# A change to a kernel

A Trainium2 kernel in Tile. Each change is traced through the code before it is run; then its result is given, and at the end why.

## The inputs

From the reference program:

~~~python
D_MODEL = 1024
BATCH = 1
SEQ = 512
DEPTH = 2
N_A_LAYERS = DEPTH // 2
N_B_LAYERS = DEPTH - N_A_LAYERS
N_DENSE_FFN = (DEPTH + 1) // 2
N_MOE_FFN = DEPTH // 2
S5_GROUP = 16
S5_GROUPS = D_MODEL // S5_GROUP
S5_STATE = 64
S5_DT_MIN = 1e-3
S5_DT_MAX = 1e-1
MLA_HEADS = 8
QK_NOPE = 128
QK_ROPE = 64
V_DIM = 128
Q_LORA = 256
KV_LORA = 128
ROPE_THETA = 10000.0
Q_BLOCK = 128
FFN_DIM = 2816
N_EXPERTS = 8
TOP_K = 2
EXPERT_DIM = 3584
ROUTE_BLOCK = 128
ALPHA = (2.0 * DEPTH) ** 0.25
BETA = (8.0 * DEPTH) ** -0.25
LN_EPS = 1e-5
RMS_EPS = 1e-6
kernel_name = 'yoco_s5_mla_moe_deepnorm'
~~~

The reference program's inputs, by name, type and shape:

~~~text
x: float32 [1, 512, 1024]
s5_lam_re: float32 [1, 64, 64]
s5_lam_im: float32 [1, 64, 64]
s5_log_step: float32 [1, 64]
s5_b_re: float32 [1, 64, 64, 16]
s5_b_im: float32 [1, 64, 64, 16]
s5_c_re: float32 [1, 64, 16, 64]
s5_c_im: float32 [1, 64, 16, 64]
s5_d: float32 [1, 1024]
s5_w_glu: float32 [1, 1024, 2048]
mla_q_w_a: float32 [1, 1024, 256]
mla_q_norm: float32 [1, 256]
mla_q_w_b: float32 [1, 256, 1536]
mla_o_w: float32 [1, 1024, 1024]
kv_w_a: float32 [1024, 192]
kv_norm: float32 [128]
kv_w_b: float32 [128, 2048]
ffn_w_in: float32 [1, 1024, 5632]
ffn_w_out: float32 [1, 2816, 1024]
moe_router: float32 [1, 1024, 8]
moe_w_in: float32 [1, 8, 1024, 7168]
moe_w_out: float32 [1, 8, 3584, 1024]
ln_g: float32 [2, 2, 1024]
ln_b: float32 [2, 2, 1024]
~~~

## The kernel

This version passes the check below. Parts that the changes do not touch are left out, as marked.

~~~python
import math
from contextlib import ExitStack
import concourse.bass as bass
import concourse.tile as tile
from concourse import mybir
F = mybir.dt.float32
R = mybir.dt.float32r
H = mybir.dt.float16
I32 = mybir.dt.int32
AF = mybir.ActivationFunctionType
OP = mybir.AluOpType
AX = mybir.AxisListType
D = 1024
KD = 8
SEQ = 512
TT = 4
G, NP, GC = 64, 64, 16
L = 8
NJ = SEQ // L
FFN = 2816
NF = FFN // 128
HEADS = 8
NE = 8
ED = 3584
# ... lines 25 to 32 stand in the diff
XS = 16.0
HS = 16.0
LNS = 608
RSQRT = 519526879.0
class Halves:
    def __init__(self, a, b):
        self.t = [a, b]
    def __getitem__(self, key):
        k = key[1]
        if isinstance(k, slice):
            return self.t[k.start // 4][(key[0], slice(k.start % 4, k.start % 4 + k.stop - k.start)) + key[2:]]
        return self.t[k // 4][(key[0], k % 4) + key[2:]]
class Stream:
# ... lines 46 to 49 left out
    def load(self, upto):
        while self.loaded < min(upto, len(self.chunks)):
# ... lines 52 to 58 left out
    def convert(self, upto, alloc=None, eng=None, scale=None):
        nc = self.k.nc
        eng = eng or nc.vector
        while self.split < min(upto, len(self.chunks)):
            i = self.split
            self.load(i + 1)
            n = max(c[2] for c in self.chunks[i])
            raw = self.raw.pop(i)[:, :n]
            if alloc:
                hi, lo = (t[:, :n] for t in alloc())
            else:
                w = self.k.wp.tile([128, 2, 2048], R, name="wf", tag="wf", bufs=2)
                hi, lo = w[:, 0, :n], w[:, 1, :n]
            parts = len(scale) if scale else 1
            for j in range(parts):
                c = slice(j * n // parts, (j + 1) * n // parts)
                if scale:
                    nc.scalar.activation(hi[:, c], raw[:, c], AF.Copy, scale=scale[j])
                    nc.vector.scalar_tensor_tensor(lo[:, c], raw[:, c], scale[j], hi[:, c].bitcast(F), op0=OP.mult,
                                                   op1=OP.subtract)
                else:
                    nc.scalar.activation(hi[:, c], raw[:, c], AF.Copy)
                    eng.tensor_sub(lo[:, c], raw[:, c], hi[:, c].bitcast(F))
            self.out[i] = (hi, lo)
            self.split += 1
    def get(self, i, ahead=True):
        self.convert(i + (2 if ahead else 1))
        self.load(i + 4)
        return self.out.pop(i)
class Kernel:
# ... lines 89 to 92 left out
    def pool(self, name, side, **kw):
        p = self.tc.alloc_tile_pool(name=name, bufs=1, side=side, **kw)
        self.pools.append(p)
        return p
    def close(self):
        for p in reversed(self.pools):
            if not p._released:
                p.release()
    def dump(self, name, ap):
        if name in self.dev.get("dump", {}):
            self.nc.sync.dma_start(self.dev["dump"][name], ap)
    def consts(self):
        nc = self.nc
        p = self.cp = self.pool("consts", "left")
        jp = p.tile([128, 128], I32, name="jp")
        nc.gpsimd.iota(jp, pattern=[[1, 128]], base=0, channel_multiplier=-1)
        self.ident = p.tile([128, 128], F, name="ident")
# ... lines 110 to 115 stand in the diff
        nc.vector.tensor_scalar(self.before, jp, 0.0, None, op0=OP.is_gt)
        self.ones = p.tile([128, 128], H, name="ones")
        nc.vector.memset(self.ones, 1.0)
        self.sm = self.pool("small", "left")
    def small(self, shape, name, dtype=F, bufs=4):
        return self.sm.tile(shape, dtype, name=name, tag=name, bufs=bufs)
    def rsqrt(self, v, n, mul, add):
        V = self.nc.vector
        h = self.small([128, 4], "rs_h")[:, :n]
        y = self.small([128, 4], "rs_y")[:, :n]
        t = self.small([128, 4], "rs_t")[:, :n]
        V.tensor_scalar(h, v, -0.5 * mul, -0.5 * add, op0=OP.mult, op1=OP.add)
        V.tensor_scalar(y.bitcast(I32), h.bitcast(I32), -0.5, RSQRT, op0=OP.mult, op1=OP.add)
        for _ in range(3):
# ... lines 130 to 136 left out
    def load_gb(self, layer, which):
        g = self.gbp.tile([128, 2, D], F, name="gb", tag="gb", bufs=1)
        for i, n in enumerate(("ln_g", "ln_b")):
            src = self.A[n][layer, which]
            self.nc.gpsimd.dma_start(g[:, i], bass.AP(tensor=src.tensor, offset=src.offset, ap=[[0, 128], [1, D]]))
        self.gb = g
        self.junk = self.gbp.tile([128, D], mybir.dt.bfloat16, name="junk", tag="junk", bufs=1)
    def ln(self, x, sums, cut=LNS):
        nc = self.nc
        V = nc.vector
        nm = self.small([128, 1], "ln_nm")
        if sums.shape[1] == 2:
            V.tensor_scalar(nm, sums[:, 0:1], sums[:, 1:2], -1.0 / D, op0=OP.add, op1=OP.mult)
        else:
            V.tensor_reduce(nm, sums, axis=AX.X, op=OP.add)
            V.tensor_scalar(nm, nm, -1.0 / D, None, op0=OP.mult)
        ss = self.small([128, 1], "ln_ss")
        nc.scalar.activation(self.junk, x, AF.Square, bias=nm, accum_out=ss)
        yield ss
        rs = self.rsqrt(ss, 1, 1.0 / D, 1e-5)
        nb = self.small([128, 1], "ln_nb")
        V.tensor_mul(nb, nm, rs)
        nc.scalar.activation(x, x, AF.Identity, scale=rs, bias=nb)
        yield
        g, b = self.gb[:, 0], self.gb[:, 1]
        for eng, c in ((V, slice(0, cut)), (nc.gpsimd, slice(cut, D))):
            eng.tensor_mul(x[:, c], x[:, c], g[:, c])
            eng.tensor_add(x[:, c], x[:, c], b[:, c])
        yield
    def bank(self, name="ps"):
        return self.ps.tile([128, 512], F, name=name, tag="ps", bufs=8)
    def transpose_tt(self, src, tt):
        nc = self.nc
        for hf in range(2):
# ... lines 171 to 174 left out
            pv = p.rearrange("p (k t) -> p k t", k=4)
# ... lines 176 to 178 left out
    def mm3(self, out, lh, ll, rh, rl, first, last, **kw):
        mm = self.nc.tensor.matmul
        mm(out, lh, rh, start=first, stop=False, **kw)
        mm(out, lh, rl, start=False, stop=False, **kw)
        mm(out, ll, rh, start=False, stop=last, **kw)
# ... lines 184 to 194 left out
    def glu_quarter(self, q, st, before=None):
        acc = [self.bank("glu") for _ in range(TT)]
# ... lines 197 to 205 left out
    def glu_last(self, st):
        ws = [st.get(6), st.get(7, False)]
        ln = []
        for tt in range(TT):
            acc = self.bank("glu")
# ... lines 211 to 223 left out
        first = [st.get(self.c_ffn, False)]
# ... lines 225 to 235 left out
        nc.vector.scalar_tensor_tensor(x, x, ALPHA, sg, op0=OP.mult, op1=OP.add, accum_out=self.lsum[:, tt, q:q + 1])
    def ffn_chunks(self):
        w = self.A["ffn_w_in"][0].rearrange("(k p) (v f) -> p k v f", p=128, v=2)
        c = []
        for f in range(NF):
            c.append([(w[:, :, v, f * 128:(f + 1) * 128], v * 1024, (v + 1) * 1024,
                       lambda d: d.rearrange("p (k f) -> p k f", k=KD)) for v in range(2)])
        w = self.A["ffn_w_out"][0].rearrange("(f p) d -> p f d", p=128)
        for f in range(0, NF, 2):
            c.append([(w[:, f:f + 2], 0, 2048, lambda d: d.rearrange("p (f d) -> p f d", f=2))])
        return c
    def ffn_in(self, st, first):
        for f in range(2):
            self.ffn_f(f, first[f], 0, 256)
            self.transpose_tt(self.X[:, 2 + f], 2 + f)
        for f in range(2):
            self.ffn_f(f, first[f], 256, 512)
        first.clear()
        for f in range(2, NF):
            self.ffn_f(f, st.get(self.c_ffn + f), 0, 512)
    def ffn_f(self, f, w, t0, t1):
        nc = self.nc
        wh, wl = w
        n = t1 - t0
        pg, pu = self.bank()[:, :n], self.bank()[:, :n]
        for v, p in enumerate((pg, pu)):
            for k in range(KD):
                c = slice(v * 1024 + k * 128, v * 1024 + (k + 1) * 128)
                self.mm3(p, wh[:, c], wl[:, c], self.xh[:, k, t0:t1], self.xl[:, k, t0:t1], k == 0, k == KD - 1)
        sg = self.tp.tile([128, 512], F, name="ffn_s", tag="ffn_s", bufs=2)[:, :n]
# ... lines 266 to 272 stand in the diff
        nc.vector.tensor_sub(hl, sg, hh.bitcast(F))
# ... lines 274 to 281 stand in the diff
        for c in range(nchunk - 2):
            w = st.get(self.c_ffn + NF + c)
            h = self.h.pop(c)
            for tt in range(TT):
                self.out_mms(acc[tt], h, tt, w, c == 0, False)
        w = [st.get(self.c_ffn + NF + c, c == nchunk - 2) for c in (nchunk - 2, nchunk - 1)]
        hs = [self.h.pop(c) for c in (nchunk - 2, nchunk - 1)]
        for tt in range(TT):
            for i in range(2):
                self.out_mms(acc[tt], hs[i], tt, w[i], False, i == 1)
            yield acc[tt]
    def out_mms(self, acc, a, tt, w, first, last):
        ts = slice(tt * 128, (tt + 1) * 128)
        for k in range(2):
            for hf in range(2):
                s = slice(k * D + hf * 512, k * D + (hf + 1) * 512)
                self.mm3(acc[hf], a[0][:, k, ts], a[1][:, k, ts], w[0][:, s], w[1][:, s], first and k == 0, last and k == 1)
    def residual(self, tt, acc):
        sums = self.small([128, 2], "res_s")
        for hf in range(2):
            x = self.X[:, tt, hf * 512:(hf + 1) * 512]
            self.nc.vector.scalar_tensor_tensor(x, x, ALPHA, acc[hf], op0=OP.mult, op1=OP.add,
                                                accum_out=sums[:, hf:hf + 1])
        return self.ln(self.X[:, tt], sums)
    def mla_chunks(self):
# ... lines 307 to 309 left out
        for kk in range(2):
            c.append([(wk[:, 4 * kk:4 * kk + 4], 0, 768, lambda d: d.rearrange("p (k n) -> p k n", k=4)),
                      (wq[:, 4 * kk:4 * kk + 4], 768, 1792, lambda d: d.rearrange("p (k n) -> p k n", k=4))])
        wb = self.A["mla_q_w_b"][0].rearrange("(k p) (h n) -> p k h n", p=128, n=192)
        c.append([(wb[:, k, :, 128:192], k * 512, (k + 1) * 512, lambda d: d.rearrange("p (h n) -> p h n", n=64))
                  for k in range(2)])
        c.append([(wb[:, k, :, 0:128], k * 1024, (k + 1) * 1024, lambda d: d.rearrange("p (h n) -> p h n", n=128))
                  for k in range(2)])
        w = self.A["kv_w_b"].rearrange("p (h v n) -> p h v n", h=HEADS, v=2)
        for v in range(2):
            c.append([(w[:, :, v], 0, 1024, lambda d: d.rearrange("p (h n) -> p h n", h=HEADS))])
        w = self.A["mla_o_w"][0].rearrange("(f p) d -> p f d", p=128)
        for f in range(0, HEADS, 2):
            c.append([(w[:, f:f + 2], 0, 2048, lambda d: d.rearrange("p (f d) -> p f d", f=2))])
        return c
    def mla_setup(self):
# ... lines 326 to 328 left out
        nc.sync.dma_start(self.cs, self.A["rope"].rearrange("(t p) v n -> p t v n", p=128))
        self.gq = mp.tile([128, 3], F, name="gq")
        q = self.A["mla_q_norm"]
        nc.sync.dma_start(self.gq[:, 0:2], bass.AP(tensor=q.tensor, offset=q.offset, ap=[[1, 128], [128, 2]]))
        kvn = self.A["kv_norm"]
        nc.sync.dma_start(self.gq[:, 2:3], bass.AP(tensor=kvn.tensor, offset=kvn.offset, ap=[[1, 128], [1, 1]]))
        nc.gpsimd.tensor_scalar(self.gq[:, 0:2], self.gq[:, 0:2], 1.0 / math.sqrt(192.0), None, op0=OP.mult)
# ... lines 336 to 342 stand in the diff
        p = self.bank()
        ts = slice(tt * 128, (tt + 1) * 128)
        for k in range(KD):
            for c0, c1, n, base in ((0, 192, 192, 0), (192, 448, 256, 768)):
                wh, wl = wa[k // 4]
                o = base + (k % 4) * n
                self.mm3(p[:, c0:c1], self.xh[:, k, ts], self.xl[:, k, ts], wh[:, o:o + n], wl[:, o:o + n],
                         k == 0 and c0 == 0, k == KD - 1, skip_group_check=True)
        b = tt % 2
        n4 = self.nt[:, b * 512:(b + 1) * 512]
        kr = self.nt[:, 1024 + b * 256:1024 + (b + 1) * 256].rearrange("p (i v n) -> p i v n", i=4, v=2)
        ss = self.small([128, 2], "ss")
        nc.scalar.activation(self.junk[:, :128], p[:, :128], AF.Square, scale=128.0 ** -0.5, accum_out=ss[:, 0:1])
        nc.scalar.activation(self.junk[:, :256], p[:, 192:448], AF.Square, scale=1.0 / 16.0, accum_out=ss[:, 1:2])
        nc.scalar.activation(kr[:, 0], p[:, 128:192].rearrange("p (v n) -> p v n", v=2), AF.Copy)
        rs = self.rsqrt(ss, 2, 1.0, 1e-6)
# ... lines 359 to 363 left out
        sw = bass.AP(tensor=k2.tensor, offset=k2.offset + 32, ap=[k2.ap[0], [-32, 2], [1, 32]])
# ... lines 365 to 370 left out
    def mla_a2(self, tt, n4):
# ... lines 372 to 376 left out
        pv = p.rearrange("p (k t) -> p k t", k=4)
        nc.scalar.activation(self.ch[:, :, ts], pv, AF.Copy)
        nc.vector.tensor_sub(self.cl[:, :, ts], pv, self.ch[:, :, ts].bitcast(F))
    def mla_rope_q(self, tt, w):
# ... lines 381 to 388 left out
        q4, t2 = (r[:, i * 512:(i + 1) * 512].rearrange("p (h v n) -> p h v n", h=HEADS, v=2) for i in range(2))
# ... lines 390 to 404 left out
        for hf in range(2):
# ... lines 406 to 414 left out
        for tt in range(TT):
# ... lines 416 to 465 left out
    def mla_pt(self, qb):
# ... lines 467 to 471 left out
        pv = p.rearrange("p (k t) -> p k t", k=4)[:, :qb + 1]
# ... lines 473 to 476 left out
    def mla_pv(self, h):
# ... lines 478 to 480 left out
        ph, pl = (t.rearrange("p (k t) -> p k t", k=4) for t in self.pt)
# ... lines 482 to 484 left out
        for kb in range(1, 4):
            s = slice(kb * 128, 512)
            self.mm3(p[:, s], vh[:, kb, hs], vl[:, kb, hs], ph[:, kb, s], pl[:, kb, s], False, False,
                     skip_group_check=True)
# ... lines 489 to 492 left out
    def mla(self, st):
        nc = self.nc
        c0 = self.c_mla
        X = self.X
        ln = []
        for tt, acc in enumerate(self.ffn_out(st)):
# ... lines 499 to 511 left out
        next(ln[3])
# ... lines 513 to 516 left out
        def a2(tt):
            self.mla_a2(tt, n4.pop(tt))
        a(0)
        self.transpose_tt(X[:, 2], 2)
        a(1)
        st.convert(c0 + 3, scale=[self.gq[:, k:k + 1] for k in range(2)])
        wr = st.out.pop(c0 + 2)
        a2(0)
        self.transpose_tt(X[:, 3], 3)
# ... lines 526 to 530 left out
        self.dump("x2", X)
        st.convert(c0 + 4, scale=[self.gq[:, k:k + 1] for k in range(2)])
        wq = st.out.pop(c0 + 3)
        a2(2)
        self.mla_rope_q(1, wr)
        self.mla_rope_t(0)
        a2(3)
        self.nt = None
        st.load(c0 + 6)
        def halves(low):
# ... lines 541 to 547 stand in the diff
        self.mla_rope_t(1)
        self.mla_rope_q(3, wr)
        del wr
        qk = self.mla_qk(0, wq, wk)
        self.mla_rope_t(2)
        self.xh.t[1] = self.xl.t[1] = None
        self.v = {}
        self.mla_v(0, [self.big.tile([128, 2048], R, name="v0", tag="r8", bufs=6) for _ in range(2)], wv)
        self.mla_v(1, [self.slot("v1") for _ in range(2)], wv)
        del wv
        self.mla_rope_t(3)
        self.rq = None
        self.pt = [self.slot("pt", low=True) for _ in range(2)]
        ep = self.pool("softmax", "left")
        self.e = [ep.tile([128, (qb + 1) * 128], F, name=f"e{qb}") for qb in range(TT)]
        st.load(c0 + 8)
        soft = []
        for h in range(HEADS + 1):
            if h == HEADS:
                wq = wk = qk = self.qa = self.ch = self.cl = None
            for qb in range(TT):
                if h:
                    low = self.mla_pt(qb)
                soft = [m for m in soft if next(m)]
                if h:
                    low()
                if h < HEADS:
                    soft.append(self.mla_soft(qb, self.mla_scores(h, qb, qk)))
                    next(soft[-1])
# ... lines 577 to 580 left out
                self.s5_xt(1)
            if h:
                self.mla_pv(h - 1)
            if h == 1:
                st.convert(c0 + 7)
                st.load(c0 + 9)
            if h == HEADS - 2:
                wq = wk = None
# ... lines 589 to 595 stand in the diff
        wo = [st.out.pop(c0 + 6 + i) for i in range(4)]
        self.route_setup()
        self.lg = None
        for tt in range(TT):
            if tt == 2:
                self.route_tt(0)
            if tt == 3:
                self.route_tt(1)
            acc = [self.bank() for _ in range(2)]
            for c in range(4):
                self.out_mms(acc, (self.xh[:, 2 * c:2 * c + 2], self.xl[:, 2 * c:2 * c + 2]), tt, wo[c], c == 0, c == 3)
            for _ in self.residual(tt, acc):
                pass
        wo.clear()
        self.route_tt(2)
        self.route_tt(3)
        self.dump("x3", X)
    def route_setup(self):
        nc = self.nc
        self.wr = self.mp.tile([128, KD, NE], F, name="wr")
        nc.sync.dma_start(self.wr, self.A["moe_router"][0].rearrange("(k p) e -> p k e", p=128))
        self.xfh, self.xfl = (self.slot(n, H, low=True).rearrange("p (t d) -> p t d", t=TT) for n in ("xfh", "xfl"))
        self.x3t = self.slot("x3t", F).rearrange("p (b k t) -> p b k t", b=2, k=KD)
    def route_tt(self, tt):
        nc = self.nc
        if self.lg is None:
            self.lg = self.bank("lg")
        lg = self.lg
        x = self.X[:, tt]
        xt = self.x3t[:, tt % 2]
        for hf in range(2):
# ... lines 627 to 630 left out
            pv = p.rearrange("p (k t) -> p k t", k=4)
# ... lines 632 to 639 left out
    def route(self, lg):
        nc = self.nc
        p = self.rp
        V = nc.vector
        bc = lambda a, s: a.to_broadcast(s)
# ... lines 645 to 651 left out
        s3 = [128, TT, NE]
        def t3(name):
            return p.tile(s3, F, name=name)
        def t2(name, n=TT):
            return p.tile([128, n], F, name=name)
# ... lines 657 to 662 left out
        m, oh = [], []
# ... lines 664 to 683 left out
        for tt in range(TT):
# ... lines 685 to 694 left out
        V.scalar_tensor_tensor(key, cnt, 8.0, ev, op0=OP.mult, op1=OP.subtract)
# ... lines 696 to 698 left out
        V.tensor_reduce(rk, gt, axis=AX.X, op=OP.add)
        rh = p.tile(s88, F, name="rh")
# ... lines 701 to 704 left out
        V.tensor_reduce(ordf, tmp, axis=AX.X, op=OP.add)
# ... lines 706 to 709 left out
        V.tensor_copy(pos, pp[:, :TT * NE].rearrange("p (t e) -> p t e", t=TT))
        V.scalar_tensor_tensor(pm, pos, 1.0, M, op0=OP.add, op1=OP.mult)
        self.pr = p.tile([128, TT, NE], F, name="pr")
        s4 = [128, NE, NE]
        for tt in range(TT):
            t4 = p.tile(s4, F, name="t4", tag="t4", bufs=2)
            V.tensor_mul(t4, rh, bc(pm[:, tt, None, :], s4))
            V.tensor_reduce(self.pr[:, tt], t4, axis=AX.X, op=OP.add)
        def late():
            tmp2 = p.tile(s88, F, name="tmp88b")
            V.tensor_mul(tmp2, rh, bc(cnt[:, None, :], s88))
            cr = t2("cr", NE)
            V.tensor_reduce(cr, tmp2, axis=AX.X, op=OP.add)
            V.tensor_tensor(cr, cr, self.capb[:, 0], op=OP.is_gt)
            self.over = t2("over", 1)
            V.tensor_reduce(self.over, cr, axis=AX.X, op=OP.add)
            V.tensor_mul(tmp2, rh, bc(self.capb[:, 1, :, None], s88))
            be = t2("be", NE)
            V.tensor_reduce(be, tmp2.rearrange("p r e -> p e r"), axis=AX.X, op=OP.add)
            row = t3("row")
            V.tensor_tensor(row, pos, bc(be[:, None, :], s3), op=OP.add)
            V.tensor_scalar(row, row, float(SLOTS - 1), None, op0=OP.min)
            d = t2("gd")
            V.tensor_sub(d, m[1], m[0])
            e = t2("ge")
            nc.scalar.activation(e, d, AF.Exp)
            g = [t2("g0"), t2("g1")]
# ... lines 737 to 749 stand in the diff
            self.G = t3("Gd")
# ... lines 751 to 789 stand in the diff
                nc.sync.dma_start(t.rearrange("p (k f) -> p k f", k=KD),
                                  wi[:, bass.ds(e, 1), :, part, c * CH:(c + 1) * CH].rearrange("p o k f -> p (o k) f"))
            else:
                nc.sync.dma_start(t.rearrange("p (f d) -> p f d", d=D),
                                  wo[:, bass.ds(e, 1), 2 * c:2 * c + 2].rearrange("p o f d -> p (o f) d"))
            self.mraw[i, part] = t
            self.nload += 1
    def moe_conv(self, i, part):
        nc = self.nc
        if i >= NE * NCH:
            return
        raw = self.mraw.pop((i, part))
        if part == 0:
            w = self.wp.tile([128, 2, 2, KD * CH], H, name="wi", tag="wf", bufs=2)
            w = [w[:, 0], w[:, 1]]
            w += [self.op.tile([128, 2 * D], H, name=n, tag=n, bufs=3) for n in ("woh", "wol")]
            self.mw[i] = w
        wih, wil, woh, wol = self.mw[i]
        hi, lo = (wih[:, part], wil[:, part]) if part < 2 else (woh, wol)
        nc.scalar.activation(hi, raw, AF.Copy, scale=WS)
        self.mlo.append((3 * i + part, lo, raw, hi))
    def moe_lo(self):
        if self.mlo:
            n, lo, raw, hi = self.mlo.pop(0)
            self.nc.vector.scalar_tensor_tensor(lo, raw, WS, hi, op0=OP.mult, op1=OP.subtract)
# ... lines 815 to 821 stand in the diff
        p = self.gbank()
        for v in range(2):
            for k in range(KD):
                s = slice(k * CH + ft * 128, k * CH + (ft + 1) * 128)
                self.mm3(p[:, v * cap:(v + 1) * cap], wih[:, v, s], wil[:, v, s], xh[:, k], xl[:, k],
                         k == 0, k == KD - 1)
        sg = self.hp.tile([128, max(CAPS)], F, name="hs", tag="hs", bufs=3)[:, :cap]
        h = self.hp.tile([128, max(CAPS)], F, name="hf", tag="hf", bufs=3)[:, :cap]
        nc.scalar.activation(sg, p[:, :cap], AF.Silu, scale=1.0 / (WS * XS))
        nc.vector.scalar_tensor_tensor(h, p[:, cap:2 * cap], HS / (WS * XS), sg, op0=OP.mult, op1=OP.mult)
        hh = self.hp.tile([128, max(CAPS)], H, name="hh", tag="hh", bufs=5)[:, :cap]
        hl = self.hp.tile([128, max(CAPS)], H, name="hl", tag="hl", bufs=5)[:, :cap]
        nc.vector.tensor_copy(hh, h)
# ... lines 835 to 860 stand in the diff
        cap = CAPS[r]
        ys = self.ys.pop(r)
        for s0 in range(0, cap, 128):
            n = min(128, cap - s0)
            yr = self.hp.tile([128, D], F, name="yr", tag="yr", bufs=2)
            for hf in range(2):
                p = self.gbank()
                for i in range(4):
                    b, o = divmod(hf * 4 + i, 3)
                    nc.tensor.transpose(p[:n, i * 128:(i + 1) * 128], ys[:, b, o * cap + s0:o * cap + s0 + n], self.ident)
# ... lines 871 to 893 stand in the diff
                self.moe_lo()
# ... lines 895 to 943 stand in the diff
        V = nc.vector
        reg = nc.values_load(flag[0:1, 0:1], min_val=0, max_val=1,
                             skip_runtime_bounds_check_because="the result of a comparison")
        with tc.If(reg > 0):
            p = self.pool("general", "right")
            ps = self.pool("general_ps", None, space=bass.MemoryType.PSUM)
            xt = p.tile([128, KD, 512], F, name="gxt")
            acc = p.tile([128, TT, D], F, name="gacc")
            for tt in range(TT):
                for k in range(KD):
                    b = ps.tile([128, 512], F, name="gp", tag="gp", bufs=6)
                    nc.tensor.transpose(b[:, :128], self.X[:, tt, k * 128:(k + 1) * 128], self.ident)
                    V.tensor_copy(xt[:, k, tt * 128:(tt + 1) * 128], b[:, :128])
                V.tensor_scalar(acc[:, tt], self.X[:, tt], ALPHA, None, op0=OP.mult)
            for e in range(NE):
                wi = self.A["moe_w_in"][0, e].rearrange("(k p) (v f) -> p k v f", p=128, v=2)
                wo = self.A["moe_w_out"][0, e].rearrange("(f p) d -> p f d", p=128)
                with tc.For_i(0, ED // 128, 1) as f:
                    w = p.tile([128, KD, 2, 128], F, name="gw", tag="gw", bufs=1)
                    for v in range(2):
                        nc.sync.dma_start(w[:, :, v], wi[:, :, v, bass.ds(f * 128, 128)])
                    w2 = p.tile([128, D], F, name="gw2", tag="gw2", bufs=1)
                    nc.sync.dma_start(w2, wo[:, bass.ds(f, 1)].rearrange("p o d -> p (o d)"))
                    b = [ps.tile([128, 512], F, name="gp", tag="gp", bufs=6) for _ in range(2)]
                    for v in range(2):
                        for k in range(KD):
                            nc.tensor.matmul(b[v], w[:, k, v], xt[:, k], start=k == 0, stop=k == KD - 1)
# ... lines 971 to 980 left out
            for tt in range(TT):
                sums = self.small([128, 1], "fin_s")
# ... lines 983 to 987 left out
    def s5_loads(self):
        nc = self.nc
        A = self.A
# ... lines 991 to 1017 left out
    def s5_tile(self, name, shape=(128, 32), dtype=F):
        return self.r2.tile(list(shape), dtype, name="s5_" + name)
    def s5_params(self):
        nc = self.nc
        V = nc.vector
# ... lines 1023 to 1058 left out
        nc.scalar.activation(sh, th, AF.Sin, scale=0.5)
# ... lines 1060 to 1152 left out
        return bass.AP(tensor=x.tensor, offset=x.offset + x.ap[1][0], ap=[x.ap[0], [-x.ap[1][0], 2]] + list(x.ap[2:]))
# ... lines 1154 to 1172 left out
    def s5_a(self, eng, h):
        A = self.wp.tile([128, 2, 16, L * GC], F, name="s5_A", tag="wf", bufs=2)
        at = lambda t0, t1: A[:, :, :, t0 * GC:t1 * GC]
# ... lines 1176 to 1182 left out
    def s5_in(self, h, A, E):
        nc = self.nc
        V = nc.vector
        S = self.S
        V.memset(S[:, :, h * 16:h * 16 + 16, 0:1], 0.0)
        def trans(b, hh):
            p = self.bank()
            at = self.r3.tile([128, 2, 2, 128], F, name="s5_at", tag="s5_at", bufs=2)
# ... lines 1191 to 1197 left out
        for b in range(4):
            q = self.bank()
            for hh in range(2):
                at = nxt
                if 2 * b + hh < 7:
                    nxt = trans(b + hh, 1 - hh)
                for i in range(2):
                    g = (h * 16 + b * 4 + hh * 2 + i) * 2
                    for part in range(2):
                        o = ((hh * 2 + i) * 2 + part) * 64
                        for par in range(2):
                            rows = slice(par * 64, par * 64 + 64)
# ... lines 1210 to 1215 left out
        V = self.nc.vector
# ... lines 1217 to 1221 left out
        for part in range(2):
# ... lines 1223 to 1225 left out
        V = self.nc.vector
        hs = slice(h * 16, h * 16 + 16)
        dec = self.dec[:, hs].rearrange("p g j -> p (g j)")
        for part in range(2):
# ... lines 1230 to 1234 left out
    def s5_c(self):
        nc = self.nc
        for part in range(2):
            for hf in range(2):
# ... lines 1239 to 1242 left out
                pv = p.rearrange("p (k g r c) -> p (k g) r c", k=4, g=4, r=2)
                for par in range(2):
                    rows = slice(par * 64, par * 64 + 64)
                    nc.scalar.activation(self.O[rows, part, hf * 16:hf * 16 + 16, 0:GC], pv[rows, :, par], AF.Copy,
                                         scale=-1.0 if part else 1.0)
# ... lines 1248 to 1253 left out
        V = self.nc.vector
# ... lines 1255 to 1267 left out
    def s5_k(self, h):
# ... lines 1269 to 1273 left out
        for par in range(2):
            rows = slice(par * 64, par * 64 + 64)
# ... lines 1276 to 1278 left out
        for v in range(2):
            b = self.bank()
            for k in range(4):
# ... lines 1282 to 1285 left out
                own, late = ([[self.bz[:, part * 1024 + pr * 64 + sh:part * 1024 + pr * 64 + sh + 64]
# ... lines 1287 to 1289 left out
                mm(b[:, k * 128:k * 128 + 2 * GC], self.ident, self.dd[:, v, h * 4 + k], start=False, stop=False,
                   skip_group_check=True)
# ... lines 1292 to 1303 left out
    def s5_y(self, dp):
# ... lines 1305 to 1308 left out
        halves = [slice(par * 64, par * 64 + 64) for par in range(2)]
# ... lines 1310 to 1328 left out
    def s5_act(self, dp):
        nc = self.nc
        y = self.ydt.pop(dp)
        for t0 in (0, 4):
# ... lines 1333 to 1335 left out
            pv = p.rearrange("p (t r j) -> p r t j", t=4, r=2)
# ... lines 1337 to 1340 left out
    def run(self):
# ... lines 1342 to 1345 left out
        self.Y = dram.tile([SLOTS, D], F, name="Y")
# ... lines 1347 to 1349 left out
        if phases != "moe":
# ... lines 1351 to 1377 left out
            st = Stream(self, self.glu_chunks() + self.ffn_chunks() + self.mla_chunks())
# ... lines 1379 to 1396 left out
            self.X = self.pool("x", "left").tile([128, TT, D], F, name="X")
# ... lines 1398 to 1412 left out
            self.sp = self.pool("s8", "right")
            self.h = {}
            for q in range(1, 3):
                self.glu_quarter(q, st)
            self.ffn_in(st, self.glu_last(st))
            self.dump("x1", self.X)
            self.load_gb(0, 1)
            self.mla(st)
            del st
            self.x3t = None
            self.sp.release()
        else:
            self.X = self.pool("x", "left").tile([128, TT, D], F, name="X")
            self.gbp = self.pool("gb", "left")
            self.mp = self.pool("mla", "left")
            self.sl = self.pool("s8_low", "right")
            self.sp = self.pool("s8", "right")
            nc.gpsimd.dma_start(self.X, self.A["x3"].rearrange("(t p) d -> p t d", p=128))
# ... lines 1431 to 1433 left out
                self.route_tt(tt)
            self.x3t = None
            self.sp.release()
        if phases == "dense":
            return self.close()
        self.rp = self.pool("route", "left")
        late = self.route(self.lg)
        self.load_gb(1, 1)
# ... lines 1442 to 1460 stand in the diff
        self.close()
def body(tc, A, out, dev=None):
    with tc.manual_schedule():
        Kernel(tc, A, out, dev).run()
_INS = ['x', 's5_lam_re', 's5_lam_im', 's5_log_step', 's5_b_re', 's5_b_im', 's5_c_re', 's5_c_im',
        's5_d', 's5_w_glu', 'mla_q_w_a', 'mla_q_norm', 'mla_q_w_b', 'mla_o_w', 'kv_w_a', 'kv_norm', 'kv_w_b',
        'ffn_w_in', 'ffn_w_out', 'moe_router', 'moe_w_in', 'moe_w_out', 'ln_g', 'ln_b']
_OUTS = [((1, 512, 1024), 'float32')]
def rope_table():
    import numpy as np
    inv = np.float32(10000.0) ** (-np.arange(0, 64, 2, dtype=np.float32) / np.float32(64))
    ang = np.arange(SEQ, dtype=np.float32)[:, None] * inv[None, :]
    return np.stack([np.cos(ang), -np.sin(ang), np.sin(ang)], axis=1).astype(np.float32)
def kernel(**inputs):
# ... lines 1475 to 1480 left out
    aps = {n: nc.dram_tensor(f"in_{n}_dram", a.shape, mybir.dt.from_np(a.dtype), kind="ExternalInput").ap()
           for n, a in arrays.items()}
    outs = [nc.dram_tensor(f"out_{i}_dram", s, mybir.dt.from_np(_np.dtype(d)), kind="ExternalOutput").ap()
            for i, (s, d) in enumerate(_OUTS)]
# ... lines 1485 to 1488 left out
~~~

## The check

Each version is built for the chip and then run in the instruction-level simulator with its race detector on. The run must end, and the outputs must be finite and agree with the reference within bounds. A version can fail by a data race, a semaphore race, a deadlock, NaN or inf, wrong values, a read of memory that it has not written, or a refusal by the build. The simulator fills memory that was never written with NaN and refuses most reads of bytes that still belong to an earlier tile. Tile gives a tile its slot at its first write; tiles of one tag take their slots in the order in which the code first writes them, while other ready work may be reordered; a deadlock over slots is found when the kernel is built.

## Change 1, to the kernel above

~~~diff
--- before.py
+++ after.py
@@ -25,8 +25,13 @@
 CH = 256
 NCH = ED // CH
 CAPS = (168, 152, 144, 136, 132, 128, 124, 120)
-BASES = tuple(sum(CAPS[:r]) for r in range(NE))
-SLOTS = sum(CAPS)
+PLAN = ((4,), (0, 7), (1, 6), (2,), (3,), (5,))
+DUE = ((0, 7), (1, 6), (2, 3), (), (5,), ())
+RANKS = [r for ph in PLAN for r in ph]
+LAST = RANKS[-1]
+BASES = {r: sum(CAPS[q] for q in RANKS[:i]) for i, r in enumerate(RANKS)} | {LAST: 0}
+SLOTS = sum(CAPS) - CAPS[LAST]
+MOE = [(r, c) for ph in PLAN for c in range(NCH) for r in ph]
 ALPHA = math.sqrt(2.0)
 NEG = -1.0e30
 WS = 1024.0
@@ -110,6 +115,8 @@
         nc.vector.tensor_scalar(self.ident, jp, 0.0, None, op0=OP.is_equal)
         self.identr = p.tile([128, 128], R, name="identr")
         nc.vector.tensor_scalar(self.identr, jp, 0.0, None, op0=OP.is_equal)
+        self.identh = p.tile([128, 128], H, name="identh")
+        nc.vector.tensor_scalar(self.identh, jp, 0.0, None, op0=OP.is_equal)
         self.maskr = p.tile([128, 128], R, name="maskr")
         nc.vector.tensor_scalar(self.maskr, jp, 0.0, NEG, op0=OP.is_gt, op1=OP.mult)
         self.before = p.tile([128, 128], H, name="before")
@@ -266,7 +273,7 @@
         nc.scalar.activation(sg, pg, AF.Silu)
         nc.vector.tensor_mul(sg, pu, sg)
         if f // 2 not in self.h:
-            h = self.slot("ffh", low=f // 2 >= 8).rearrange("p (a f t) -> p a f t", a=2, f=2)
+            h = self.slot("ffh", low=f // 2 >= 9).rearrange("p (a f t) -> p a f t", a=2, f=2)
             self.h[f // 2] = (h[:, 0], h[:, 1])
         hh, hl = (h[:, f % 2, t0:t1] for h in self.h[f // 2])
         nc.scalar.activation(hh, sg, AF.Copy)
@@ -274,8 +281,8 @@
     def slot(self, name, dtype=R, low=False):
         shape = [128, 4096 if dtype == H else 2048]
         if low:
-            return self.sl.tile(shape, dtype, name=name, tag="s8", bufs=3)
-        return self.sp.tile(shape, dtype, name=name, tag="s8", bufs=8)
+            return self.sl.tile(shape, dtype, name=name, tag="s8", bufs=2)
+        return self.sp.tile(shape, dtype, name=name, tag="s8", bufs=9)
     def ffn_out(self, st):
         nchunk = NF // 2
         acc = [[self.bank() for _ in range(2)] for _ in range(TT)]
@@ -336,7 +343,7 @@
         view = lambda t: t.rearrange("p (k t) -> p k t", k=4)
         self.ch, self.cl = view(self.slot("ch")), view(self.slot("cl"))
         self.qa = [view(self.slot("qa")) for _ in range(2)]
-        self.nt = self.slot("nt", F, low=True)
+        self.nt = self.slot("nt", F)
         self.rq = [self.slot("rq", F, low=True) for _ in range(2)]
     def mla_a(self, tt, wa):
         nc = self.nc
@@ -541,7 +548,7 @@
             t = self.slot("wkv", low=low)
             return t[:, :1024], t[:, 1024:]
         skv = [self.gq[:, 2:3]]
-        st.convert(c0 + 5, alloc=lambda: halves(True), scale=skv)
+        st.convert(c0 + 5, alloc=lambda: halves(False), scale=skv)
         st.convert(c0 + 6, alloc=lambda: halves(False), scale=skv)
         wk, wv = st.out.pop(c0 + 4), st.out.pop(c0 + 5)
         self.mla_rope_q(2, wr)
@@ -589,7 +596,7 @@
                 st.convert(c0 + 8)
                 st.load(c0 + 10)
             if h == HEADS - 1:
-                st.convert(c0 + 9, alloc=lambda: (self.slot("wo"), self.slot("wo", low=True)))
+                st.convert(c0 + 9, alloc=lambda: (self.slot("wo"), self.slot("wo")))
         st.convert(c0 + 10, alloc=lambda: (self.slot("wo"), self.slot("wo")))
         self.v = self.pt = None
         ep.release()
@@ -737,13 +744,22 @@
             V.tensor_scalar(g[1], e, 1.0, None, op0=OP.add)
             V.reciprocal(g[0], g[1])
             V.tensor_mul(g[1], e, g[0])
-            self.gate = g
+            self.gate = []
             self.rows = []
             t = t3("trow")
             rf = t2("rf")
+            own = t2("own")
+            rl = bc(rh[:, LAST, None, :], s3)
             for i in range(2):
+                V.tensor_mul(t, oh[i], rl)
+                V.tensor_reduce(own, t, axis=AX.X, op=OP.add)
+                V.tensor_scalar(own, own, -1.0, 1.0, op0=OP.mult, op1=OP.add)
+                gi = t2(f"gi{i}")
+                V.tensor_mul(gi, g[i], own)
+                self.gate.append(gi)
                 V.tensor_mul(t, oh[i], row)
                 V.tensor_reduce(rf, t, axis=AX.X, op=OP.add)
+                V.tensor_mul(rf, rf, own)
                 ri = p.tile([128, TT], I32, name=f"ri{i}")
                 V.tensor_copy(ri, rf)
                 self.rows.append(ri)
@@ -751,39 +767,52 @@
             V.tensor_mul(self.G, oh[0], bc(g[0][:, :, None], s3))
             V.tensor_mul(t, oh[1], bc(g[1][:, :, None], s3))
             V.tensor_add(self.G, self.G, t)
+            V.tensor_mul(t, self.G, rl)
+            self.glast = t2("glast")
+            V.tensor_reduce(self.glast, t, axis=AX.X, op=OP.add)
         return late
-    def dispatch(self, r):
+    def dispatch(self, r, share=False):
         nc = self.nc
         cap = CAPS[r]
-        sel = self.dp.tile([128, TT, max(CAPS)], H, name="sel", tag="sel", bufs=2)
+        sel = self.hp.tile([128, TT, max(CAPS)], H, name="sel", tag="sel", bufs=2)
         for tt in range(TT):
             nc.vector.tensor_scalar(sel[:, tt, :cap], self.iof[:, 1:cap + 1], self.pr[:, tt, r:r + 1], None,
                                     op0=OP.is_equal)
-        out = []
+        t = self.xep.tile([128, 2 * KD * max(CAPS)], H, name="xe", tag="xe", bufs=4)[:, :2 * KD * cap]
+        t = t.rearrange("p (a k s) -> p a k s", a=2, k=KD)
+        n = min(512 // cap, 4)
         for part, x in enumerate((self.xfh, self.xfl)):
-            xe = self.xep.tile([128, KD, cap], H, name=f"xe{r}{part}")
-            for b, (k0, k1) in enumerate(((0, 3), (3, 6), (6, 8))):
+            for k0 in range(0, KD, n):
+                k1 = min(k0 + n, KD)
                 p = self.gbank()
                 for k in range(k0, k1):
                     for tt in range(TT):
                         nc.tensor.matmul(p[:, (k - k0) * cap:(k - k0 + 1) * cap], x[:, tt, k * 128:(k + 1) * 128],
                                          sel[:, tt, :cap], start=tt == 0, stop=tt == TT - 1)
                 pv = p[:, :(k1 - k0) * cap].rearrange("p (k s) -> p k s", s=cap)
-                if (b + part) % 2:
-                    nc.vector.tensor_copy(xe[:, k0:k1], pv)
+                if share and (part + k0 // n) % 2:
+                    nc.vector.tensor_copy(t[:, part, k0:k1], pv)
                 else:
-                    nc.scalar.activation(xe[:, k0:k1], pv, AF.Copy)
-            out.append(xe)
-        self.xe[r] = out
+                    nc.scalar.activation(t[:, part, k0:k1], pv, AF.Copy)
+                if k1 == KD and part:
+                    self.xe[r] = (t[:, 0], t[:, 1])
+                yield
+        if r == LAST:
+            p = self.gbank()
+            for tt in range(TT):
+                nc.tensor.matmul(p[:cap, tt * 128:(tt + 1) * 128], sel[:, tt, :cap], self.identh, start=True, stop=True)
+            self.selt = self.hp.tile([128, 512], R, name="selt")
+            nc.scalar.activation(self.selt[:cap], p[:cap], AF.Copy)
+            yield
     def gbank(self):
-        return self.pg.tile([128, 512], F, name="gu", tag="gu", bufs=5)
+        return self.pg.tile([128, 512], F, name="gu", tag="gu", bufs=3)
     def moe_load(self, upto):
         nc = self.nc
         wi = self.A["moe_w_in"][0].rearrange("e (k p) (v f) -> p e k v f", p=128, v=2)
         wo = self.A["moe_w_out"][0].rearrange("e (f p) d -> p e f d", p=128)
         while self.nload < min(upto, 3 * NE * NCH):
             i, part = divmod(self.nload, 3)
-            r, c = divmod(i, NCH)
+            r, c = MOE[i]
             e = self.ereg[r]
             t = self.big.tile([128, 2048], F, name="mraw", tag="r8", bufs=6)
             if part < 2:
@@ -815,7 +844,7 @@
             self.moe_load(n + 7)
     def moe_in(self, i, ft):
         nc = self.nc
-        r, c = divmod(i, NCH)
+        r, c = MOE[i]
         cap = CAPS[r]
         wih, wil = self.mw[i][:2]
         xh, xl = self.xe[r]
@@ -835,26 +864,41 @@
         nc.vector.tensor_sub(hl, h, hh)
         self.mh[i, ft] = (hh, hl)
     def moe_out(self, i):
-        r, c = divmod(i, NCH)
+        r, c = MOE[i]
         cap = CAPS[r]
         woh, wol = self.mw.pop(i)[2:]
+        direct = cap <= 128
         if c == 0:
-            self.y = self.py.tile([128, 3, 512], F, name="y", tag="y", bufs=1)
+            n = 2 if direct else 3
+            self.y[r] = self.py.tile([128, n, 512], F, name=f"y{n}", tag=f"y{n}", bufs=1)
+        y = self.y[r]
         for ft in range(2):
             hh, hl = self.mh.pop((i, ft))
+            first, last = c == 0 and ft == 0, c == NCH - 1 and ft == 1
+            if direct:
+                for hf in range(2):
+                    s = slice(ft * D + hf * 512, ft * D + (hf + 1) * 512)
+                    self.mm3(y[:cap, hf], hh, hl, woh[:, s], wol[:, s], first, last)
+                continue
             for dt in range(KD):
                 b, o = divmod(dt, 3)
                 s = slice(ft * D + dt * 128, ft * D + (dt + 1) * 128)
-                first = c == 0 and ft == 0 and o == 0
-                self.mm3(self.y[:, b, o * cap:(o + 1) * cap], woh[:, s], wol[:, s], hh, hl,
-                         first, c == NCH - 1 and ft == 1, skip_group_check=True)
+                self.mm3(y[:, b, o * cap:(o + 1) * cap], woh[:, s], wol[:, s], hh, hl, first and o == 0, last,
+                         skip_group_check=True)
     def moe_y(self, r):
         nc = self.nc
         cap = CAPS[r]
+        y = self.y.pop(r)
+        if cap <= 128:
+            yr = self.hp.tile([128, D], F, name="yr", tag="yr", bufs=2)
+            for hf in range(2):
+                nc.scalar.activation(yr[:cap, hf * 512:(hf + 1) * 512], y[:cap, hf], AF.Copy, scale=1.0 / (WS * HS))
+            nc.gpsimd.dma_start(self.Y[BASES[r]:BASES[r] + cap], yr[:cap])
+            return
         ys = self.hp.tile([128, 3, 512], F, name="ys", tag="ys", bufs=1)
         for b in range(3):
             n = (2 if b == 2 else 3) * cap
-            nc.scalar.activation(ys[:, b, :n], self.y[:, b, :n], AF.Copy, scale=1.0 / (WS * HS))
+            nc.scalar.activation(ys[:, b, :n], y[:, b, :n], AF.Copy, scale=1.0 / (WS * HS))
         self.ys[r] = ys
     def moe_rows(self, r):
         nc = self.nc
@@ -871,23 +915,63 @@
                 nc.scalar.activation(yr[:n, hf * 512:(hf + 1) * 512], p[:n], AF.Copy)
             row = BASES[r] + s0
             nc.gpsimd.dma_start(self.Y[row:row + n], yr[:n])
-    def moe(self):
-        tot = NE * NCH
-        self.mraw, self.mw, self.mh, self.ys, self.mlo = {}, {}, {}, {}, []
+    def moe_sum(self):
+        nc = self.nc
+        self.acc = [self.slot("acc", F, low=True).rearrange("p (t d) -> p t d", t=2) for _ in range(2)]
+        self.acc = [a[:, t] for a in self.acc for t in range(2)]
+        for tt in range(TT):
+            nc.gpsimd.tensor_scalar(self.acc[tt], self.X[:, tt], ALPHA, None, op0=OP.mult)
+            yield
+        yg = []
+        def add():
+            tt, i, y = yg.pop(0)
+            nc.vector.scalar_tensor_tensor(self.acc[tt], y, self.gate[i][:, tt:tt + 1], self.acc[tt], op0=OP.mult,
+                                           op1=OP.add)
+        for tt in range(TT):
+            for i in range(2):
+                if len(yg) == 2:
+                    add()
+                    yield
+                y = self.hp.tile([128, D], F, name="yr", tag="yr", bufs=2)
+                nc.gpsimd.indirect_dma_start(out=y, out_offset=None, in_=self.Y,
+                                             in_offset=bass.IndirectOffsetOnAxis(ap=self.rows[i][:, tt:tt + 1], axis=0))
+                yg.append((tt, i, y))
+        for _ in range(2):
+            yield
+            add()
+        yield
+    def moe(self, late):
+        tot = len(MOE)
+        self.mraw, self.mw, self.mh, self.ys, self.mlo, self.y = {}, {}, {}, {}, [], {}
         self.nload = 0
         self.moe_load(6)
-        for r in range(NE):
-            self.dispatch(r)
-            if r == 3:
-                for part in range(3):
-                    self.moe_conv(0, part)
-                    self.moe_lo()
-                self.moe_conv(1, 0)
-        self.xfh = self.xfl = None
-        self.dp.release()
-        self.sl.release()
-        self.hp = self.pool("moe_h", "right")
-        pending = None
+        for r in PLAN[0]:
+            for _ in self.dispatch(r, True):
+                pass
+        for part in range(3):
+            self.moe_conv(0, part)
+            self.moe_lo()
+        self.moe_conv(1, 0)
+        late()
+        work = [[g for r in due for g in [self.dispatch(r)]] for due in DUE]
+        work[-1].append(self.moe_sum())
+        pieces = [sum(2 * -(-KD // min(512 // CAPS[r], 4)) + (r == LAST) for r in due) for due in DUE]
+        pieces[-1] = 13
+        phase = [p for p, ph in enumerate(PLAN) for _ in range(NCH * len(ph))]
+        steps = [2 * (NCH * len(ph) - 1) for ph in PLAN]
+        done = [0] * len(PLAN)
+        at = [0] * len(PLAN)
+        def fill(i):
+            p = phase[min(i, tot - 1)]
+            at[p] += 1
+            while work[p] and done[p] * steps[p] < pieces[p] * at[p]:
+                done[p] += 1
+                if next(work[p][0], True) is True:
+                    work[p].pop(0)
+                    done[p] -= 1
+            if p == len(DUE) - 2 and not any(work[:-1]):
+                self.xfh = self.xfl = None
+        pending = []
         for i in range(tot + 1):
             if i < tot:
                 self.moe_conv(i + 1, 1)
@@ -895,49 +979,68 @@
                 self.moe_in(i, 0)
                 self.moe_conv(i + 1, 2)
                 self.moe_lo()
+                fill(i)
                 self.moe_in(i, 1)
                 self.moe_conv(i + 2, 0)
                 self.moe_lo()
-            if pending is not None:
-                self.moe_rows(pending)
-                pending = None
+                if MOE[i][1] == NCH - 1:
+                    del self.xe[MOE[i][0]]
+            if pending:
+                self.moe_rows(pending.pop(0))
+            if i < tot:
+                fill(i)
             if i > 0:
                 self.moe_out(i - 1)
-                if i % NCH == 0:
-                    self.moe_y(i // NCH - 1)
-                    pending = i // NCH - 1
-        self.moe_rows(pending)
+                r, c = MOE[i - 1]
+                if c == NCH - 1 and r != LAST:
+                    self.moe_y(r)
+                    if r in self.ys:
+                        pending.append(r)
+        for w in work:
+            for g in w:
+                list(g)
     def finish(self):
         nc = self.nc
         V = nc.vector
-        p = self.fp = self.pool("finish", "right")
+        p = self.hp
+        cap = CAPS[LAST]
         bad = p.tile([128, TT + 1], H, name="bad")
         V.tensor_copy(bad[:, TT:], self.over)
-        ys = {}
-        for tt in range(TT):
-            for i in range(2):
-                y = p.tile([128, D], F, name="yg", tag="yg", bufs=8)
-                nc.gpsimd.indirect_dma_start(out=y, out_offset=None, in_=self.Y,
-                                             in_offset=bass.IndirectOffsetOnAxis(ap=self.rows[i][:, tt:tt + 1], axis=0))
-                ys[tt, i] = y
-        for tt in range(TT):
-            r = p.tile([128, D], F, name="fr", tag="fr", bufs=2)
-            V.tensor_scalar(r, self.X[:, tt], ALPHA, None, op0=OP.mult)
-            sums = self.small([128, 1], "fin_s")
-            V.scalar_tensor_tensor(r, ys[tt, 0], self.gate[0][:, tt:tt + 1], r, op0=OP.mult, op1=OP.add)
-            V.scalar_tensor_tensor(r, ys[tt, 1], self.gate[1][:, tt:tt + 1], r, op0=OP.mult, op1=OP.add, accum_out=sums)
-            ss, *_ = self.ln(r, sums)
-            nc.sync.dma_start(self.out[0, tt * 128:(tt + 1) * 128], r)
+        y = self.y.pop(LAST)
+        yh, yl = (p.tile([128, D], R, name=n, tag="yr", bufs=2).rearrange("p (v d) -> p v d", v=2) for n in ("yh", "yl"))
+        for hf in range(2):
+            nc.scalar.activation(yh[:cap, hf], y[:cap, hf], AF.Copy, scale=1.0 / (WS * HS))
+            V.scalar_tensor_tensor(yl[:cap, hf], y[:cap, hf], 1.0 / (WS * HS), yh[:cap, hf].bitcast(F), op0=OP.mult,
+                                   op1=OP.subtract)
+        ln = []
+        def end(tt):
+            ss, gen = ln[tt]
+            next(gen)
+            next(gen)
+            nc.sync.dma_start(self.out[0, tt * 128:(tt + 1) * 128], self.acc[tt])
             ok = self.small([128, 1], "ok")
             V.tensor_scalar(ok, ss, 3.0e38, None, op0=OP.is_lt)
             V.tensor_scalar(bad[:, tt:tt + 1], ok, -1.0, 1.0, op0=OP.mult, op1=OP.add)
+        for tt in range(TT):
+            sums = self.small([128, 2], "res_s")
+            for hf in range(2):
+                b = self.gbank()
+                for i, part in enumerate((yh, yl)):
+                    nc.tensor.matmul(b, self.selt[:cap, tt * 128:(tt + 1) * 128], part[:cap, hf], start=i == 0, stop=i == 1)
+                a = self.acc[tt][:, hf * 512:(hf + 1) * 512]
+                V.scalar_tensor_tensor(a, b, self.glast[:, tt:tt + 1], a, op0=OP.mult, op1=OP.add,
+                                       accum_out=sums[:, hf:hf + 1])
+            gen = self.ln(self.acc[tt], sums)
+            ln.append((next(gen), gen))
+            if tt:
+                end(tt - 1)
+        end(TT - 1)
         ps = self.gbank()
         nc.tensor.matmul(ps[:, :TT + 1], self.ones, bad, start=True, stop=True)
         nb = p.tile([128, 1], F, name="nb")
         V.tensor_reduce(nb, ps[:, :TT + 1], axis=AX.X, op=OP.add)
         flag = self.rp.tile([128, 1], I32, name="flag")
         V.tensor_scalar(flag, nb, 0.0, None, op0=OP.is_gt)
-        p.release()
         return flag
     def general(self, flag):
         nc, tc = self.nc, self.tc
@@ -1442,19 +1545,20 @@
         self.ereg = [nc.values_load(self.order[0:1, r:r + 1], engines=[mybir.EngineType.SP], min_val=0, max_val=NE - 1,
                                     skip_runtime_bounds_check_because="a sum of at most one index under 8")
                      for r in range(NE)]
-        late()
         psA.release()
-        self.dp = self.pool("dispatch", "right")
+        self.hp = self.pool("moe_h", "right")
         self.pg = self.pool("psG", None, space=bass.MemoryType.PSUM)
         self.py = self.pool("psY", None, space=bass.MemoryType.PSUM)
         self.xep = self.pool("xe", "left")
         self.xe = {}
         self.op = self.pool("moe_out", "left")
-        self.moe()
+        self.moe(late)
+        flag = self.finish()
+        self.acc = None
         self.hp.release()
+        self.sl.release()
         self.op.release()
         self.xep.release()
-        flag = self.finish()
         self.py.release()
         self.pg.release()
         self.general(flag)
~~~

### Trace

1. The diff in order.
   - `PLAN`, `DUE`, `RANKS`, `LAST`, `MOE`: a new expert order. `BASES` becomes a dict and `SLOTS` shrinks.
   - `identh`: a new H constant.
   - `slot`: low `bufs` 3 to 2, high 8 to 9. `ffh`, `nt`, `wkv` and `wo` change side.
   - `late`: `own`, `gi`, `glast`; gates and rows masked for `LAST`.
   - `dispatch`: becomes a generator; `xe` gets one tag with 4 slots; `selt` is new.
   - `gbank`: 5 to 3. `y` splits into tags `y3` and `y2`.
   - `moe_out`/`moe_y`: a direct form for `cap <= 128`.
   - `moe_sum`: gathers inside the last phase. `moe`: `fill` spreads the work.
   - `finish`: adds the last expert by matmul. `run`: pools reordered.

2. Constants. `RANKS` = 4,0,7,1,6,2,3,5 and `LAST` = 5. Bases: 4 at 0, 0 at 132, 7 at 300, 1 at 420, 6 at 572, 2 at 696, 3 at 840, ending at 976. `SLOTS` = 1104 − 128 = 976, so the rows tile exactly. The lines that fill `capb` are left out; indexing `BASES[r]` works on the dict, and nothing printed iterates it.

3. PSUM: `gu` 3 + `y3` 3 + `y2` 2 = 8 banks, allocated after `psA.release()`. This fills the Trainium skill's eight banks and no more. For rank 0, `o * cap` ends at 3·168 = 504, inside a bank. `moe_in` uses 2·168 = 336 columns.

4. Do the low slots starve with two? Chunks 9 and 10 of `ffh` go low and 0–8 go high: 2 and 9. Then `rq` takes two, `pt` two after `self.rq = None`, then `xfh`/`xfl`, then `acc`. Each pair's last readers are issued before the next pair's first write, so no pair needs a third slot.

5. Do the high slots starve with nine? A first count of two slots for each `wkv` would give ch, cl, qa×2, wk×2, wv×2, v1×2 = 10.
   That count is wrong: `halves` makes one `t` and returns its two halves. The live set is 4 + 1 + 1 + 2, and one more for `qk`, = 9, and `nt` is finished by `a2(3)` before `wk` is written. At `h == HEADS - 1`, `wk` has ended at `wq = wk = None`, so the extra `wo` takes that place. At each moment the move adds at most one tile and the pool gained one slot.

6. `fill` by hand. Phase 0 has 14 items, `steps[0]` = 26 and `pieces[0]` = 6 + 4 = 10 (rank 0 has n = 3, so three blocks per part; rank 7 has n = 4, so two). At `at` = 1, 0 < 10 runs one piece; when rank 0 ends, `next(..., True)` pops it and undoes the count. At `at` = 26, which is i = 12, all ten are done. Both `xe` entries exist before `moe_in(14, 0)` reads `self.xe[0]`. Phases 1 and 2 have 54 steps and finish likewise. In phase 4, `pieces` is 4 + 1 = 5; the generator is popped at `at` = 27, and then `xfh` is dropped.

7. `xe` slots. Rank 4 takes one, 0 and 7 two more, 1 the fourth. Rank 6 reuses rank 4's, whose last read is `moe_in(13, 1)`, issued in the earlier phase. Ranks 2 and 3 reuse those of 0 and 7; 5 reuses another finished one. No generator needs a slot whose reader comes later, so no cycle forms. `sel` has two slots and generators run one after another.

8. Direct products. `self.mm3(y[:cap, hf], hh, hl, ...)`: stationary `[128, cap]`, moving `[128, 512]`, output `[cap, 512]`, one bank per `hf`. `first` is true once per bank, so the first-matmul flag clears nothing that another open group uses; the Trainium skill makes the region a bank by quadrants, and the `y2` and `y3` banks are distinct. In the transposed form `first and o == 0` starts each bank once and later columns find clear bits. In pair phases both accumulators are open, in different tags.

9. Is `y3` overwritten early? At i = 14, `moe_out(13)` is followed by `moe_y(4)`; rank 0's accumulator is first written at i = 15. `moe_rows` drains `ys` one iteration later, before the next `moe_y` that needs the single `ys` slot.

10. Do the gathers see all of `Y`? `moe_y(3)` comes at the first item of phase 5 and `moe_rows(3)` at the second. In phase 5, `steps` is 26 and `pieces` 13: the four `ALPHA` pieces run at `at` = 1, 3, 5, 7, and the first gathers at `at` = 9, the fifth item. All writers precede, and `Y` is a tracked tile. Rows masked by `own` become 0, a row written for rank 4, with gate 0. Yields: 4 + 6 + 3 = 13, matching. `yg` holds at most two, and `add()` comes before a third `yr` tile.

11. `finish`. `selt` is written in `dispatch(5)`: four matmuls into distinct columns, each opening its own group, none accumulating later. It is `[slot, token]`. The product `selt[:cap, ...]` by `yh`, `yl` contracts 128 slots and gives `[128, 512]`. Both operands are R and written by ScalarE or VectorE first. `yl` takes one PSUM input and one SBUF input, within the Trainium skill's limit of one tensor from PSUM. `glast` is the sum of `G * rl` and scales as the ordinary gate did. `sums` is `[128, 2]`, the branch `ln` has. `end` advances the generator to its third yield before the store.

12. Pools and space. Right: `sl`, then `hp`, released in reverse; left: `xep`, `op`, likewise; PSUM `pg`, `py`, likewise. Before padding to 32 bytes, the new peak of the MoE part is sl 16384 + hp 26464 + xe 21504 + out 24576 = 88928 bytes; the old dispatch peak was 24576 + 2688 + 35328 + 24576 = 87168. Growth is about 2 KiB with `identh` and the route tiles. The old kernel also held 90112 in the two `s8` pools plus 5120 of softmax; the whole total cannot be formed because pools are left out.

13. With three `gu` banks, does PE stall for ever? Each bank's readers are issued directly after its matmuls in `moe_in`, `dispatch`, `moe_rows` and `finish`, so a writer waits only on earlier instructions.

14. No fault was met. The riskiest new access is `acc` taking the low slots of `xfh`/`xfl`; it is closed by `dispatch(5)` finishing in phase 4, before `moe_sum` starts. What remains open is the unseen `capb` filling and a space total that cannot be added up. The forecast is a pass.

Verdict before the run: it passes the check (chance of passing: 77 in 100).

### Result

The version passed the check.

## Why change 1 passed

A near version produced NaN or inf:

~~~text
NonfiniteError: Y_79 has 12288 nan elements, 9.375% of the runs that the gather moves
~~~

From that version to this one:

~~~diff
--- before.py
+++ after.py
@@ -922,5 +922,5 @@
         for tt in range(TT):
             nc.gpsimd.tensor_scalar(self.acc[tt], self.X[:, tt], ALPHA, None, op0=OP.mult)
-        yield
+            yield
         yg = []
         def add():
@@ -957,5 +957,5 @@
         work[-1].append(self.moe_sum())
         pieces = [sum(2 * -(-KD // min(512 // CAPS[r], 4)) + (r == LAST) for r in due) for due in DUE]
-        pieces[-1] = 10
+        pieces[-1] = 13
         phase = [p for p, ph in enumerate(PLAN) for _ in range(NCH * len(ph))]
         steps = [2 * (NCH * len(ph) - 1) for ph in PLAN]
~~~

The weak point is the gather from `self.Y` running while the last other expert's rows are still being stored. Rank 3 has cap 136, so `moe_y(3)` only fills `ys`. Its rows 840–975 reach `Y` in `moe_rows(pending.pop(0))` at the second item of the last phase, between that item's two `fill` calls.

`steps[-1]` is 26. With a `yield` per `tt` and `pieces[-1] = 13`, the four `ALPHA` pieces run at `at` 1, 3, 5 and 7, and the first gathers at `at` = 9, the fifth item. The stores then come first in program order, and Tile can order the read after the write.

The near version has one `yield` for all four and 10 pieces. Its second piece meets `1 * 26 < 10 * 3` at `at` = 3, the first `fill` of the second item, ahead of `moe_rows(3)`. The gather is written before the store, so no dependency makes it wait. The message fits: 12288 / 1024 = 12 rows of 128, which is 9.375%. They are likely tokens routed to rank 3; the message does not name the rows.

The deciding rule comes from the code's order, and the message shows the never-written NaN.

On a chip. No chip run of this version is shown, and a pass in the simulator leaves that open.

The trace in hindsight. Step 10 decided it: it placed `moe_rows(3)` at the second item and the first gathers at `at` = 9, and its 4 + 6 + 3 = 13 is right. Step 12's 26464 for `hp` omits the few bytes of `bad` and `nb`, which `finish` now takes from that pool. Step 14 names `acc` over `xfh`/`xfl` as the riskiest access; the near run shows the gather schedule was a real edge, which step 10 had already closed. Step 2 rested on left-out lines for `capb`, and step 12 could not form the space total; the pass settles both for this build and these inputs.

To carry over. When a gather is spread by a work counter among the items that still store its source, compute the counter value of the first gather and compare it with the item that issues the last store, including a store deferred by one item.
